# A change to a kernel

A Trainium2 kernel in raw Bass. Each change is traced through the code before it is run; then its result is given, and at the end why.

## The inputs

From the reference program:

~~~python
D_MODEL = 1024
BATCH = 1
SEQ = 1024
DEPTH = 2
DEC_BATCH = 8
DEC_SEQ = 8
PAST_LEN = 4096
PAGE_SIZE = 128
HEAD_DIM = 64
A_HEADS = 8
A_KV_HEADS = 2
A_GROUP = A_HEADS // A_KV_HEADS
A_WINDOW = 128
A_Q = A_HEADS * HEAD_DIM
A_KV = A_KV_HEADS * HEAD_DIM
B_WIDTH = D_MODEL // 2
CONV_WIDTH = 3
C_WIDTH = D_MODEL // 2
POOL_WINDOWS = (2, 4, 8, 16)
C_GROUPS = len(POOL_WINDOWS)
C_GROUP_WIDTH = C_WIDTH // C_GROUPS
POOL_MAX = max(POOL_WINDOWS)
D_HEADS = 8
D_QKV = D_HEADS * HEAD_DIM
D_BRANCHES = ((128, 1), (512, 4), (2048, 16))
D_WINDOW_MAX = max(w for w, _ in D_BRANCHES)
EVEN_IN = A_Q + 2 * A_KV + 3 * B_WIDTH
EVEN_MIX = A_Q + B_WIDTH
ODD_IN = C_WIDTH + 3 * D_QKV
ODD_MIX = C_WIDTH + D_QKV
D_MLP = 4 * D_MODEL
N_EVEN = (DEPTH + 1) // 2
N_ODD = DEPTH // 2
DEEPNORM_ALPHA = (2 * DEPTH) ** 0.25
DEEPNORM_BETA = (8 * DEPTH) ** -0.25
LN_EPS = 1e-5
kernel_name = "hybrid_swa_conv_pool_dilated_step"
~~~

The reference program's inputs, by name, type and shape:

~~~text
x_prompt: float32 [1, 1024, 1024]
x_sample: float32 [8, 8, 1024]
cache_a_k: float32 [1, 8, 128, 2, 64]
cache_a_v: float32 [1, 8, 128, 2, 64]
state_b_conv: float32 [1, 8, 2, 512]
state_c_pool: float32 [1, 8, 15, 512]
cache_d_k: float32 [1, 8, 2048, 8, 64]
cache_d_v: float32 [1, 8, 2048, 8, 64]
even_w_in: float32 [1, 1024, 2304]
even_b_in: float32 [1, 2304]
a_sinks: float32 [1, 8]
b_conv_w: float32 [1, 3, 512]
even_w_out: float32 [1, 1024, 1024]
even_b_out: float32 [1, 1024]
odd_w_in: float32 [1, 1024, 2048]
odd_b_in: float32 [1, 2048]
c_w_group: float32 [1, 4, 128, 128]
c_scale: float32 [1, 512]
odd_w_out: float32 [1, 1024, 1024]
odd_b_out: float32 [1, 1024]
mlp_w1: float32 [2, 1024, 4096]
mlp_w2: float32 [2, 4096, 1024]
ln1_g: float32 [2, 1024]
ln1_b: float32 [2, 1024]
ln2_g: float32 [2, 1024]
ln2_b: float32 [2, 1024]
~~~

## The kernel

This version passes the check below. Parts that the changes do not touch are left out, as marked.

~~~python
import numpy as np
import concourse.bass as bass
from concourse import mybir
from contextlib import ExitStack
P = 128
D_MODEL, SEQ, DEC_BATCH, DEC_SEQ = 1024, 1024, 8, 8
NS = DEC_BATCH * DEC_SEQ
NT = SEQ + NS
KC = D_MODEL // P
HD = 64
A_HEADS, A_WINDOW = 8, 128
B_WIDTH, CONV_W = 512, 3
# ... lines 13 to 18 left out
EPS = 1e-5
QSCALE = HD ** -0.5
NEG = -1.0e30
# ... lines 22 to 24 left out
N_TILES = 9
# ... lines 26 to 29 left out
NORM_ORDER = (0, 1, 2, 3, 4, 5, 8, 6, 7)
NORM_SUPER = (1, 9, 11, 19)
EVEN_IN, EVEN_OUT, MLP_TILES, ODD_IN, ODD_OUT = 18, 8, 64, 16, 8
T_EIN = 0
T_EOUT = T_EIN + EVEN_IN
T_MLP = (T_EOUT + EVEN_OUT, T_EOUT + EVEN_OUT + MLP_TILES + ODD_IN + ODD_OUT)
T_OIN = T_MLP[0] + MLP_TILES
T_OOUT = T_OIN + ODD_IN
# ... lines 38 to 40 left out
C_EBIN = 0
C_CONV = C_EBIN + EVEN_IN
C_OBIN = C_CONV + CONV_W * 4
C_CSCALE = C_OBIN + ODD_IN
C_LNG = C_CSCALE + 4
C_LNB = C_LNG + 3 * KC
N_COLS = C_LNB + 3 * KC
U_EIN = 0
U_EOUT = U_EIN + 3 * EVEN_IN
# ... lines 50 to 55 stand in the diff
LN_AT = {0: 7, 2: 8}
BACK_AT = {**{p: (1, (2 * p, 2 * p + 1)) for p in range(4)}, **{8 + p: (2, (2 * p, 2 * p + 1)) for p in range(4)}}
RESIDUAL_AT = {4: 0, 5: 1, 6: 2, 7: 3, 8: 4, 9: 5, 13: 8, 15: 6, 17: 7}
XS_IN, XS_MIX0, XS_LN0, XS_LN1, XS_MIX1, XS_LN2 = 0, 3, 9, 33, 57, 63
XS_LN = (XS_LN0, XS_LN1, XS_LN2)
NB_D = 10
KEYS_D = NB_D * P + NS
# ... lines 63 to 68 left out
def build(nc, io):
# ... lines 70 to 72 left out
    with ctx:
        place = [nc.sbuf_base + (-nc.sbuf_base) % 64]
        def at(name, shape, dtype, offset):
            return nc.alloc_sbuf_tensor_at(name, shape, dtype, offset=offset)
# ... lines 77 to 80 left out
        def small(name, shape):
            n = 4
            for s in shape[1:]:
                n *= s
            return at(name, shape, F32, room(n))
        R = KC * NT * 4
        o_xr, o_hr, o_xs = room(N_TILES * 4096), room(R), room(2 * R)
        o_ws, o_wr, o_scr = room(NSLOT * 8192), room(NRAW * 4096), room(18432)
        X = at("X", [P, KC, NT], F32, o_xr)
        XS = at("XS", [P, 2, KC, NT], F32R, o_xs)
# ... lines 91 to 94 left out
        XT = at("XT", [P, N_TILES, 1024], F32, o_xr)
        XR = at("XR", [P, 2, 384], F32, o_scr)
        TG = at("TG", [P, 2, 1024], F32, o_scr + 3072)
# ... lines 98 to 102 left out
        BAS = at("BAS", [P, 4, 192], F32, q + 8192)
# ... lines 104 to 112 left out
        BA = at("BA", [P, 2, 4, 256], F32, o_scr + 10240)
# ... lines 114 to 123 left out
        SMB = at("SMB", [P, 2, 2, SEQ], F32, o_xs)
        SML = at("SML", [P, 2, 2, SEQ // 2], F32, o_xs + 16384)
        KC0 = at("KC0", [P, 4, 512], F32, o_xs + 24576)
        KC1 = at("KC1", [P, 4, 512], F32, o_xs + 32768)
        KC2 = at("KC2", [P, 4, 256], F32, o_xs + 40960)
        VCD = at("VCD", [P, NB_D, 512], F32, o_xs + 45056)
        PTL = at("PTL", [P, 8, P], F32, o_xs + 65536)
# ... lines 131 to 136 left out
        IDN = small("IDN", [P, P])
        COLS = small("COLS", [P, N_COLS])
        SINK = small("SINK", [P, 12])
        RC = small("RC", [P, 4, 16])
        CS = small("CS", [P, 4, DEC_BATCH, 2 + DEC_SEQ])
        BCO = small("BCO", [P, 4, 2])
        o_kn = room(2048)
        KN = at("KN", [NS, 512], F32, o_kn)
        PK = at("PK", [P, 4, P], F32R, o_kn)
        VN = small("VN", [NS, 512])
        US = small("US", [P, 4, DEC_BATCH, POOL_HIST + DEC_SEQ])
        UO = small("UO", [P, 4, POOL_HIST])
# ... lines 149 to 154 stand in the diff
        NW = small("NW", [P, 2])
        NSINK = small("NSINK", [P, 12])
        MXS = small("MXS", [P, 3])
        MNA = small("MNA", [P, 2, 2])
        MND = small("MND", [P, 4, 2])
        SMU = small("SMU", [P, 4, 2])
        RDD = small("RDD", [P, 4, 2])
        SUS = small("SUS", [P, 1])
        RDS = small("RDS", [P, 1])
        MNS = small("MNS", [P, 4])
        DS = small("DS", [P, 4])
        ES = small("ES", [P, 4])
        SUM = small("SUM", [P, 4])
        RD = small("RD", [P, 4])
        GW = at("GW", [P, 4, P], F32, o_xr + R)
        SEL = small("SEL", [P, P])
        OS = small("OS", [P, P])
        assert place[0] <= nc.sbuf_top, (place[0], nc.sbuf_top)
        PS = ctx.enter_context(nc.psum_tensor("PS", [P, 8, 512], F32))
        def bank(b, n=512):
            return PS[:, b, 0:n]
        def sem(name):
            return ctx.enter_context(nc.semaphore(name))
        x_in = [sem(f"x_in{g}") for g in range(3)]
        x_in0b, x0_half, rc_in, gw_in = sem("x_in0b"), sem("x0_half"), sem("rc_in"), sem("gw_in")
# ... lines 180 to 185 stand in the diff
        states_in, qs_ready, bas_in, vca_in = sem("states_in"), sem("qs_ready"), sem("bas_in"), sem("vca_in")
        w_in = [sem(f"w_in{r}") for r in range(NRAW)]
        w_hi, w_split = sem("w_hi"), sem("w_split")
        p_mm, p_evac = sem("p_mm"), sem("p_evac")
        h_mm, h_evac, h_sq, hid_hi, hid_ready = sem("h_mm"), sem("h_evac"), sem("h_sq"), sem("hid_hi"), sem("hid_ready")
        x_hi, x_split, res_ready = sem("x_hi"), sem("x_split"), sem("res_ready")
        mv_ready, std_ready, rs_ready, zn_ready = sem("mv_ready"), sem("std_ready"), sem("rs_ready"), sem("zn_ready")
        bt_mm, b_evac, b_hi = sem("bt_mm"), sem("b_evac"), sem("b_hi")
        dve_link, vt_mm, vt_evac = sem("dve_link"), sem("vt_mm"), sem("vt_evac")
        kn_mm, kn_evac = sem("kn_mm"), sem("kn_evac")
        sa_mm, sa_min, sa_exp, sa_prob, pta_mm, pta_evac = (sem("sa_mm"), sem("sa_min"), sem("sa_exp"),
                                                            sem("sa_prob"), sem("pta_mm"), sem("pta_evac"))
        oa_mm, oa_evac = sem("oa_mm"), sem("oa_evac")
        th_in = [sem("th_in0"), sem("th_in1")]
        sd_mm, sd_min, sd_exp, sd_prob = sem("sd_mm"), sem("sd_min"), sem("sd_exp"), sem("sd_prob")
        pt_mm, pt_evac, od_mm, od_evac = sem("pt_mm"), sem("pt_evac"), sem("od_mm"), sem("od_evac")
        ks_in, vs_in, bs_in = [sem(f"ks_in{e}") for e in range(3)], sem("vs_in"), sem("bs_in")
        qbd_zero, qbd_ready, ss_mm, ss_taken = sem("qbd_zero"), sem("qbd_ready"), sem("ss_mm"), sem("ss_taken")
        bs_tail, ss_exp, rds_ready = sem("bs_tail"), sem("ss_exp"), sem("rds_ready")
        bco_ready, uo_ready, po_ready = sem("bco_ready"), sem("uo_ready"), sem("po_ready")
        copied, stored_a, stored_d, stored_y = sem("copied"), sem("stored_a"), sem("stored_d"), sem("stored_y")
        stored_s, y_hi, y_split = sem("stored_s"), sem("y_hi"), sem("y_split")
        def back_bank(k):
            return 2 + k % 2
        def high_by_vector(l, g):
            return l % 2 == 0 and g > 0
        def ring(l, g):
            return 2 if high_by_vector(l, g) else 4
# ... lines 214 to 219 stand in the diff
            q = [t in tiles for tiles in TILE_SETS].index(True)
            if t == N_TILES - 1:
                return ROW_BASE[R] + 16
            return ROW_BASE[R] + row_units(R, q)[-1][0] + 1
        def row_units(R, q):
            first = SET_UNIT[q] + (2 if R in NORM_SUPER and q == 4 else 0)
            return [(first + 2 * i + n, t, n) for i, t in enumerate(TILE_SETS[q]) for n in range(2)]
        def row_bank(q, t, n, lead):
            banks = SET_BANKS[q]
            if q == 0 and not lead:
                banks = (4, 5, 0, 1)
            return banks[2 * TILE_SETS[q].index(t) + n]
        def col(i, n=P):
            return COLS[0:n, i:i + 1]
# ... lines 234 to 279 left out
        def _(sp):
# ... lines 281 to 284 left out
            def weight_loop(i, t0, j):
                t = 8 * i + (t0 + j)
                sp.wait_ge(w_split, t - NRAW + 1)
                sp.dma_start(WR[:, (t0 + j) % NRAW, :],
                             io["w"][bass.ds(t, 1), :, :].rearrange("a p n -> (a p) n")).then_inc(w_in[(t0 + j) % NRAW], 16)
# ... lines 290 to 313 left out
            def rows_in(q):
                tiles = TILE_SETS[q]
                if len(tiles) == 1:
                    sp.dma_start(XT[0:NS, tiles[0], :], io["xt"][SEQ:NT, :]).then_inc(x0_in[q], 16)
# ... lines 318 to 321 left out
            sp.dma_start(TG[:, 0, :], io["rows"][0, :, :]).then_inc(tables_in, 16)
# ... lines 323 to 336 left out
            for e in range(2):
                sp.dma_start(TG[:, e, :], io["rows"][1 + e, :, :]).then_inc(tables_in, 16)
# ... lines 339 to 346 left out
            for e in range(2):
                sp.dma_start(TG[:, e, :], io["rows"][3 + e, :, :]).then_inc(tables_in, 16)
# ... lines 349 to 351 left out
            sp.dma_start(TG[:, 0, :], io["rows"][5, :, :]).then_inc(tables_in, 16)
# ... lines 353 to 355 left out
            sp.dma_start(io["spill"][:, 0:6, :], XT[:, 0:6, :]).then_inc(spilled, 16)
            sp.wait_ge(res_ready, 27)
            sp.dma_start(io["spill"][:, 6:9, :], XT[:, 6:9, :]).then_inc(spilled, 16)
# ... lines 359 to 416 left out
            for q, tiles in enumerate(TILE_SETS):
                t = slice(tiles[0], tiles[-1] + 1)
                sp.dma_start(XT[:, t, :], io["spill"][:, t, :]).then_inc(xr_in[q], 16)
            sp.wait_ge(pt_mm, turn["values", DEC_BATCH - 1] + 1)
            for e in range(2):
                sp.dma_start(TG[:, e, :], io["rows"][6 + e, :, :]).then_inc(tables_in, 16)
# ... lines 423 to 438 left out
            for e in range(2):
                sp.dma_start(TG[:, e, :], io["rows"][8 + e, :, :]).then_inc(tables_in, 16)
            for n, t in enumerate(NORM_ORDER):
                r = rows_of(t)
                sp.wait_ge(y_ready, n + 1)
                sp.dma_start(io["y"][t * P:t * P + r, :], XT[0:r, t, :]).then_inc(stored_y, 16)
            sp.wait_ge(stored_y, 16 * N_TILES)
# ... lines 446 to 449 left out
        def _(pool):
            def rest(slot, raw, hi):
                pool.wait_ge(w_hi, hi)
                pool.tensor_tensor(WS[:, slot, 1, :], WR[:, raw, :], WS[:, slot, 0, :].bitcast(F32),
                                   ALU.subtract).then_inc(w_split, 1)
            def one(t):
                rest(t % NSLOT, t % NRAW, t + 1)
            def ln_low(l, g, chunks):
                c0, gw = GROUP[g]
                for k in chunks:
                    pool.wait_ge(b_hi, 24 * l + 8 * g + k + 1)
                    pool.tensor_tensor(XS[:, 1, k, c0:c0 + gw], turned_back(l, g, k),
                                       XS[:, 0, k, c0:c0 + gw].bitcast(F32), ALU.subtract).then_inc(x_split, 1)
# ... lines 463 to 472 left out
            def mlp(l):
                t0 = T_MLP[l]
# ... lines 475 to 489 left out
        def _(act):
# ... lines 491 to 494 left out
            def split_high(stage, src, groups=(0, 1, 2), halves=(0, 1)):
                for g in groups:
# ... lines 497 to 501 left out
                    for h in halves:
# ... lines 503 to 505 left out
                        act.activation(XS[:, 0, k, c0:c0 + gw], src[:, k, c0:c0 + gw], ACT.Copy).then_inc(x_hi, 1)
# ... lines 507 to 514 left out
            def ln_back(l, g, chunks):
                c0, gw = GROUP[g]
                for k in chunks:
# ... lines 518 to 520 left out
                    act.activation(turned_back(l, g, k), bank(back_bank(k), gw), ACT.Identity,
                                   scale=col(C_LNG + KC * l + k), bias=col(C_LNB + KC * l + k)).then_inc(b_evac, 1)
                for k in chunks:
                    if not high_by_vector(l, g):
                        act.wait_ge(b_evac, 24 * l + 8 * g + k + 1)
                        act.activation(XS[:, 0, k, c0:c0 + gw], turned_back(l, g, k), ACT.Copy).then_inc(b_hi, 1)
            def ln_scale(l, p):
                n, t = 9 * l + p, NORM_ORDER[p]
                r = rows_of(t)
                act.wait_ge(rs_ready, n + 1)
                act.activation(XT[0:r, t, :], XT[0:r, t, :], ACT.Identity,
                               scale=RS[0:r, n % 2:n % 2 + 1], bias=NM[0:r, n % 2:n % 2 + 1]).then_inc(zn_ready, 1)
            def ln_root(l, p):
                n, r = 9 * l + p, rows_of(NORM_ORDER[p])
                act.wait_ge(mv_ready, n + 1)
                act.activation(SD[0:r, n % 2:n % 2 + 1], MV[0:r, n % 2, 1:2], ACT.Sqrt,
                               bias=EPSC[0:r, :]).then_inc(std_ready, 1)
# ... lines 538 to 559 left out
            def v_evac(n, g, dst, last):
                act.wait_ge(vt_mm, n + 1)
                b = PS[:, 4 + n % 2, 0:384].rearrange("p (t f) -> p t f", t=3)
                if g < 2:
                    act.activation(dst, b, ACT.Copy).then_inc(vt_evac, 1)
                else:
                    act.activation(dst, b[:, 0:2, :], ACT.Copy)
                    act.activation(last, b[0:NS, 2, :], ACT.Copy).then_inc(vt_evac, 1)
# ... lines 568 to 571 left out
            act.activation(KN[:, 0:P], PS[0:NS, 4, 0:P], ACT.Copy).then_inc(kn_evac, 1)
# ... lines 573 to 576 left out
            def a_exp(n):
# ... lines 578 to 580 left out
                for i in range(4):
                    ins = act.activation(SMA[:, i, 0:w], SMA[:, i, 0:w], ACT.Exp, scale=-1.0, bias=MNS[:, i:i + 1],
                                         accum_out=SUM[:, i:i + 1])
                ins.then_inc(sa_exp, 1)
            def a_turned(n):
# ... lines 586 to 590 left out
                if n < N_JOBS_A - 1:
                    act.activation(PTA[:, 0:4 * nk, :], src[:, 0:4 * nk, :], ACT.Copy).then_inc(pta_evac, 1)
                else:
                    act.activation(PTA[:, 0:4, :], src[:, 0:4, :], ACT.Copy)
                    act.activation(PTA[0:NS, 4:8, :], src[0:NS, 4:8, :], ACT.Copy).then_inc(pta_evac, 1)
            def a_out(n):
                pair, qb, w, nk, k0 = job_a(n)
                act.wait_ge(oa_mm, n + 1)
                if n < N_JOBS_A - 1:
                    act.activation(Y[:, 2 * pair:2 * pair + 2, qb * P:qb * P + P],
                                   PS[:, 4, 0:256].rearrange("p (c f) -> p c f", c=2), ACT.Copy).then_inc(oa_evac, 1)
# ... lines 602 to 615 left out
            def hidden_super(l, i, weave, copy):
                for g, (c0, gw) in enumerate(GROUP):
                    for j in range(4):
# ... lines 619 to 623 left out
                        act.activation(RT[:, u % 2, 0:gw], bank(4 + u % 2, gw), ACT.Relu).then_inc(h_evac, 1)
# ... lines 625 to 627 left out
                        act.activation(ST[:, u % 2, 0:gw], RT[:, u % 2, 0:gw], ACT.Square).then_inc(h_sq, 1)
                        act.wait_ge(h_sq, n + 1)
                        act.activation(HID[:, 0, j, c0:c0 + gw], ST[:, u % 2, 0:gw], ACT.Copy).then_inc(hid_hi, 1)
# ... lines 631 to 657 left out
            act.activation(KN[:, :], PS[0:NS, 3, :], ACT.Copy).then_inc(kn_evac, 1)
            def d_exp(m):
                w = P * (step_d(m)[1] + 1)
                for h in range(2):
                    act.wait_ge(sd_min, 2 * unit_base[m + 1] - 1 + h)
                    act.activation(probs_d(m)[:, h, 0:w], probs_d(m)[:, h, 0:w], ACT.Exp, scale=-1.0,
                                   bias=MND[:, m % 4, h:h + 1], accum_out=SMU[:, m % 4, h:h + 1]).then_inc(sd_exp, 1)
            def d_turned(m, e):
# ... lines 666 to 670 left out
                act.activation(turned_d(m)[:, i:i + n, :],
                               PS[:, turn_bank(k), 0:n * P].rearrange("p (b f) -> p b f", f=P), ACT.Copy).then_inc(pt_evac, 1)
            def q_block_diag(b):
                s = b % 2
                act.activation(QBD[0:HD, s, :, 0:DEC_SEQ], Y[0:HD, 4:8, SEQ + 8 * b:SEQ + 8 * b + 8], ACT.Copy)
                act.activation(QBD[HD:P, s, :, DEC_SEQ:2 * DEC_SEQ], Y[HD:P, 4:8, SEQ + 8 * b:SEQ + 8 * b + 8],
                               ACT.Copy).then_inc(qbd_ready, 1)
# ... lines 678 to 690 left out
            def s_scaled(b):
# ... lines 692 to 694 left out
                act.activation(OS[:, :], PS[:, turn_bank(k), 0:P], ACT.Copy, scale=RDS[:, 0:1]).then_inc(pt_evac, 1)
            def s_output(b):
# ... lines 697 to 700 left out
                act.activation(Y[HD:P, 4:8, SEQ + 8 * b:SEQ + 8 * b + 8], o[HD:P, :, DEC_SEQ:2 * DEC_SEQ], ACT.Copy)\
# ... lines 702 to 711 left out
            def mix_high(piece):
                k = slice(2 * piece, 2 * piece + 2)
                act.activation(XS[:, 0, k, 0:GROUP[0][1]], Y[:, k, 0:GROUP[0][1]], ACT.Copy).then_inc(y_hi, 1)
# ... lines 715 to 733 left out
            act.wait_ge(pt_mm, turn["s", DEC_BATCH - 1, 2] + 1)
            mix_high(0)
            mix_high(1)
            split_high(2, Y, (1,), (0,))
            new_tokens_step(STEPS_D)
            split_high(2, Y, (2,), (0,))
            act.wait_ge(od_evac, STEPS_D)
# ... lines 741 to 748 stand in the diff
            def link(ins):
                links[0] += 1
                ins.then_inc(dve_link, 1)
                dve.wait_ge(dve_link, links[0])
            def split_low(stage, src, groups=(0, 1, 2), halves=(0, 1)):
                for g in groups:
                    c0, gw = GROUP[g]
                    for h in halves:
                        k = slice(h * KC // 2, (h + 1) * KC // 2)
                        dve.wait_ge(x_hi, (2 * g + h, 6 + 3 * h + g, 11 + 3 * h + g)[stage] + 1)
                        ins = dve.tensor_tensor(XS[:, 1, k, c0:c0 + gw], src[:, k, c0:c0 + gw],
                                                XS[:, 0, k, c0:c0 + gw].bitcast(F32), ALU.subtract)
# ... lines 761 to 764 left out
            def w_high(t):
                dve.wait_ge(w_in[t % NRAW], 16 * (t // NRAW + 1))
                dve.tensor_copy(WS[:, t % NSLOT, 0, :], WR[:, t % NRAW, :]).then_inc(w_hi, 1)
# ... lines 768 to 770 left out
            def ln_weave(l, v):
                if v in LN_AT:
                    ln_stats(l, LN_AT[v])
                if v in BACK_AT and high_by_vector(l, BACK_AT[v][0]):
# ... lines 775 to 779 left out
                    for k in chunks:
# ... lines 781 to 783 left out
                        dve.tensor_tensor(XS[:, 1, k, c0:c0 + gw], turned_back(l, g, k),
                                          XS[:, 0, k, c0:c0 + gw].bitcast(F32), ALU.subtract).then_inc(x_split, 1)
            def ln_stats(l, p):
                n, t = 9 * l + p, NORM_ORDER[p]
                r, e = rows_of(t), slice(n % 2, n % 2 + 1)
                dve.wait_ge(r_evac, sums_of(NORM_SUPER[l], t))
                if n >= 2:
                    dve.wait_ge(zn_ready, min(n - 1, 27))
# ... lines 792 to 803 stand in the diff
                                              op0=ALU.add, op1=ALU.mult))
                link(dve.scalar_tensor_tensor(out=NW[0:r, e], in0=NW[0:r, e], scalar=-0.5, in1=RS[0:r, e],
# ... lines 806 to 817 stand in the diff
                dve.wait_ge(tables_in, 16 * (3, 6, 8)[l])
                link(dve.scalar_tensor_tensor(out=XT[0:r, t, :], in0=XT[0:r, t, :], scalar=ALPHA, in1=TG[0:r, 0, :],
                                              op0=ALU.mult, op1=ALU.mult))
                if l == 1:
                    dve.wait_ge(tables_used, 1)
                    dve.tensor_tensor(XT[0:r, t, :], XT[0:r, t, :], TG[0:r, 1, :], ALU.add).then_inc(res_ready, 1)
                else:
                    dve.scalar_tensor_tensor(out=XT[0:r, t, :], in0=TG[0:r, 1, :], scalar=ALPHA, in1=XT[0:r, t, :],
                                             op0=ALU.mult, op1=ALU.add).then_inc(res_ready, 1)
            def taken(u):
                return bank(6 + u % 2)
            w_high(0)
            dve.memset(EPSC[:, :], EPS)
            split_low(0, X, (0,), (0,))
            w_high(1)
            split_low(0, X, (0,), (1,))
            w_high(2)
            dve.wait_ge(cols_in, 32)
            def ein_evac(t, g, u):
                c0, gw = GROUP[g]
                ps = taken(u)[:, 0:gw]
                bias = col(C_EBIN + t)
                pw = gw - (NS if g == 2 else 0)
                dve.wait_ge(p_mm, u + 1)
                if t == 0:
                    dve.wait_ge(x_split, g + 1)
                    dve.tensor_scalar(KTA[:, c0:c0 + gw], ps, bias, None, ALU.add).then_inc(p_evac, 1)
                elif t == 1:
                    if g >= 2:
                        dve.wait_ge(vt_mm, g - 1)
                    dve.tensor_scalar(VT0[:, g % 2, 0:gw], ps, bias, None, ALU.add).then_inc(p_evac, 1)
                elif t < 6:
                    dve.tensor_scalar(Y[:, t - 2, c0:c0 + gw], ps, bias, -QSCALE, ALU.add, ALU.mult).then_inc(p_evac, 1)
                else:
                    j, kind = divmod(t - 6, 3)
                    if kind == 0:
                        dve.tensor_scalar(HT[:, c0:c0 + gw], ps, bias, None, ALU.add).then_inc(p_evac, 1)
                        dve.wait_ge(p_evac, u + 1)
                    elif kind == 1:
# ... lines 857 to 866 left out
                        for out, taps in parts:
                            link(dve.tensor_scalar(out, taps[0], col(C_CONV + j), None, ALU.mult))
                            for i in (1, 2):
                                ins = dve.scalar_tensor_tensor(out=out, in0=taps[i], scalar=col(C_CONV + 4 * i + j),
# ... lines 871 to 875 left out
                    else:
                        dve.scalar_tensor_tensor(out=Y[:, 4 + j, c0:c0 + gw], in0=ps, scalar=bias,
                                                 in1=CV[:, c0:c0 + gw], op0=ALU.add, op1=ALU.mult).then_inc(p_evac, 1)
            def a_bias(n):
# ... lines 880 to 890 left out
                for half in range(2):
                    for e in range(2):
                        i = 2 * half + e
                        head = 8 + i if sample else 4 * half + 2 * pair + e
                        bias = BAS[:, i, :] if sample else BA[:, half, 2 * pair + e, 256 - w:256]
                        ins = dve.tensor_tensor_reduce(out=SMA[:, i, 0:w], in0=s[:, i, 0:w], in1=bias, scale=1.0,
                                                       scalar=NSINK[:, head:head + 1], op0=ALU.add, op1=ALU.min,
                                                       accum_out=MNS[:, i:i + 1])
                link(ins)
                for half in range(2):
                    h0 = 8 + 2 * half if sample else 4 * half + 2 * pair
                    ins = dve.tensor_tensor(DS[:, 2 * half:2 * half + 2], SINK[:, h0:h0 + 2],
                                            MNS[:, 2 * half:2 * half + 2], ALU.add)
                ins.then_inc(sa_min, 1)
            def a_norm(n):
                pair, qb, w, nk, k0 = job_a(n)
                dve.wait_ge(sa_exp, n + 1)
                link(dve.tensor_tensor(SUM[:, :], SUM[:, :], ES[:, :], ALU.add))
                link(dve.reciprocal(RD[:, :], SUM[:, :]))
                for i in range(4):
                    ins = dve.tensor_scalar(SMA[:, i, 0:w], SMA[:, i, 0:w], RD[:, i:i + 1], None, ALU.mult)
# ... lines 912 to 916 left out
            for s in range(4):
                for g in range(3):
                    for j in range(4):
                        u = 12 * s + 4 * g + j
                        if u == 12:
                            dve.wait_ge(states_in, 16 * 8)
                            dve.wait_ge(x_split, 3)
                            link(dve.memset(CB[:, 0:2], 0.0))
                            link(dve.tensor_scalar(NSINK[:, :], SINK[:, :], -1.0, None, ALU.mult))
                        ein_evac(4 * s + j, g, u)
                        if g == 2:
                            w_high(4 * s + j + NSLOT)
                        if u == 1:
                            w_high(3)
# ... lines 931 to 937 left out
                        a_slot(u - 12)
            for g in range(3):
                for j in range(2):
                    u = 48 + 2 * g + j
                    ein_evac(16 + j, g, u)
                    if g == 2:
                        w_high(16 + j + NSLOT)
# ... lines 945 to 952 stand in the diff
            def pack(src, chunk):
                dve.tensor_copy(PK.rearrange("p k (e f) -> p k e f", e=2),
                                src[:, :, chunk:chunk + 4, SEQ:NT].rearrange("p e k f -> p k e f")).then_inc(packed, 1)
            def freed(base, k):
                dve.wait_ge(w_free, base + (k + 1))
            def norm_super(R, t0):
                l, base = NORM_SUPER.index(R), ROW_BASE[R]
                sums(base, R, 0)
                ln_stats(l, 0)
                ln_stats(l, 1)
                sums(base, R, 1)
                ln_stats(l, 2)
                ln_stats(l, 3)
# ... lines 966 to 989 stand in the diff
                    dve.wait_ge((xr_in if l else x0_in)[q], 16)
                    for t in tiles:
                        if l == 0:
                            r = rows_of(t)
                            dve.wait_ge(tables_in, 16)
                            dve.scalar_tensor_tensor(out=XT[0:r, t, :], in0=XT[0:r, t, :], scalar=ALPHA, in1=TG[0:r, 0, :],
                                                     op0=ALU.mult, op1=ALU.add).then_inc(res_ready, 1)
                    if l == 0:
                        dve.wait_ge(res_ready, (2, 4, 5, 7, 9)[q])
                    if q == 4:
                        for k in range(3):
                            freed(3 * R, k)
                            w_high((T_OOUT if l else T_EOUT) + NSLOT + k)
                    sums(ROW_BASE[R], R, q)
# ... lines 1004 to 1010 left out
                w_high((T_OOUT if l else T_EOUT) + NSLOT + 3)
                dve.wait_ge(x_split, (XS_MIX0, XS_MIX1)[l] + 6)
                pack(XS, 4)
            def hidden_low(l, i, weave):
                for g, (c0, gw) in enumerate(GROUP):
                    for j in range(4):
                        u = 4 * g + j
                        if weave is not None:
                            ln_weave(weave, 2 * u)
                        dve.wait_ge(hid_hi, 12 * i + (H_UNITS * l + u + 1))
                        dve.tensor_tensor(HID[:, 1, j, c0:c0 + gw], ST[:, u % 2, 0:gw],
                                          HID[:, 0, j, c0:c0 + gw].bitcast(F32), ALU.subtract).then_inc(hid_ready, 1)
                        if g == 2:
                            if weave is not None:
                                w_high(T_MLP[l] + j + NSLOT)
                            else:
                                w_high_loop(i, T_MLP[l] + j + NSLOT)
                        if weave is not None:
# ... lines 1029 to 1031 left out
            def down_super(l, i):
                R = 2 + 10 * l
                for q, tiles in enumerate(TILE_SETS):
# ... lines 1035 to 1038 left out
                    if q == 4:
                        for k in range(3):
                            freed(3 * i + 3 * R, k)
                            w_high_loop(i, T_MLP[l] + k + 2 * NSLOT)
                    sums(18 * i + ROW_BASE[R], R, q)
                w_high_loop(i, T_MLP[l] + 3 + 2 * NSLOT)
            def mlp(l):
                hidden_low(l, 0, 2 * l)
                down_super(l, 0)
                hidden_low(l, 1, None)
                with dve.Fori(1, N_HB - 1) as i:
                    down_super(l, i)
                    hidden_low(l, i + 1, None)
                if l == 0:
# ... lines 1053 to 1059 stand in the diff
            pack(XS, 0)
            dve.memset(XT[NS:P, N_TILES - 1, :], 0.0)
            out_first(0)
            norm_super(1, T_MLP[0])
            mlp(0)
            def oin_evac(s, g, j, u):
                c0, gw = GROUP[g]
                ps = taken(u)[:, 0:gw]
                bias = col(C_OBIN + 4 * s + j)
                dve.wait_ge(p_mm, u + 1)
                if s == 0:
                    dve.tensor_scalar(Y[:, 4 + j, c0:c0 + gw], ps, bias, -QSCALE, ALU.add, ALU.mult).then_inc(p_evac, 1)
                elif s == 1:
                    if g == 2:
                        dve.tensor_scalar(US[:, j, :, POOL_HIST:],
                                          ps[:, gw - NS:gw].rearrange("p (b i) -> p b i", b=DEC_BATCH), bias, None, ALU.add)
                        gw -= NS
                    dve.tensor_scalar(Y[:, j, c0:c0 + gw], ps[:, 0:gw], bias, None, ALU.add).then_inc(p_evac, 1)
                elif s == 2:
                    if g == 0 and j == 0:
                        dve.wait_ge(spilled, 32)
                    dve.tensor_scalar(KTD[:, j, c0:c0 + gw], ps, bias, None, ALU.add).then_inc(p_evac, 1)
                else:
                    dve.tensor_scalar(VT1[:, (4 * g + j) % 2, 0:gw], ps, bias, None, ALU.add).then_inc(p_evac, 1)
            def pooled_sums(c, part):
                u, src, dst, step = Y[:, c, 0:SEQ], PA, PB, 2
                if part == 0:
                    dve.tensor_copy(UO[:, c, :], Y[:, c, SEQ - POOL_HIST:SEQ]).then_inc(uo_ready, 1)
                    dve.tensor_copy(PA[:, 16:17], u[:, 0:1])
                    link(dve.tensor_tensor(PA[:, 17:16 + SEQ], u[:, 1:SEQ], u[:, 0:SEQ - 1], ALU.add))
                while step < POOL_WINDOWS[c]:
                    if (step > 2) == (part > 0):
                        link(dve.tensor_tensor(dst[:, 16:16 + SEQ], src[:, 16:16 + SEQ], src[:, 16 - step:16 - step + SEQ], ALU.add))
                    src, dst, step = dst, src, 2 * step
            def pooled(c):
# ... lines 1095 to 1110 left out
                dve.scalar_tensor_tensor(out=PO[:, SEQ:NT].rearrange("p (b i) -> p b i", b=DEC_BATCH),
                                         in0=src[:, :, POOL_HIST:], scalar=1.0 / w, in1=us[:, :, POOL_HIST:],
                                         op0=ALU.mult, op1=ALU.subtract).then_inc(po_ready, 1)
# ... lines 1114 to 1149 left out
            def d_scores(m):
# ... lines 1151 to 1157 left out
                for e, (k, nk) in enumerate(us):
                    u = unit_base[m] + e
                    dve.wait_ge(sd_mm, u + 1)
                    for h in range(2):
# ... lines 1162 to 1164 left out
                        dve.tensor_tensor_reduce(out=probs_d(m)[:, h, k * P:(k + nk) * P],
                                                 in0=bank(2 * (u % 2) + h, nk * P),
                                                 in1=TH[:, c % 2, h, SEQ - w + k * P:SEQ - w + (k + nk) * P],
                                                 scale=1.0, scalar=MNA[:, m // 2 % 2, h:h + 1] if e else -NEG,
                                                 op0=ALU.add, op1=ALU.min, accum_out=low).then_inc(sd_min, 1)
            def d_norm(m):
# ... lines 1171 to 1173 left out
                for h in range(2):
                    dve.tensor_scalar(probs_d(m)[:, h, 0:w], probs_d(m)[:, h, 0:w], RDD[:, m % 4, h:h + 1], None,
                                      ALU.mult).then_inc(sd_prob, 1)
            def d_output(m):
                c, qb = step_d(m)
                dve.wait_ge(od_mm, m + 1)
                dve.tensor_copy(Y[:, 4 + c, qb * P:qb * P + P], bank(7, P)).then_inc(od_evac, 1)
            def s_scores(b, e):
# ... lines 1182 to 1190 left out
                dve.tensor_tensor_reduce(out=SMS[:, k0:k1], in0=bank(6, k1 - k0), in1=BS[:, k0:k1], scale=1.0,
                                         scalar=MXS[:, e - 1:e] if e else -NEG, op0=ALU.add, op1=ALU.min,
                                         accum_out=MXS[:, e:e + 1]).then_inc(ss_taken, 1)
            def s_weight(b):
                dve.wait_ge(ss_exp, b + 1)
                dve.reciprocal(RDS[:, :], SUS[:, :]).then_inc(rds_ready, 1)
            dve.memset(QBD[:, :, :, :], 0.0).then_inc(qbd_zero, 1)
            def mix_low(piece):
                k = slice(2 * piece, 2 * piece + 2)
                dve.wait_ge(y_hi, piece + 1)
                ins = dve.tensor_tensor(XS[:, 1, k, 0:GROUP[0][1]], Y[:, k, 0:GROUP[0][1]],
                                        XS[:, 0, k, 0:GROUP[0][1]].bitcast(F32), ALU.subtract)
# ... lines 1203 to 1223 left out
            mix_low(0)
            dve.wait_ge(pt_mm, turn["values", DEC_BATCH - 1] + 1)
            mix_low(1)
            for j in range(2, 4):
                w_high(T_OOUT + j)
            split_low(2, Y, (1,), (0,))
# ... lines 1230 to 1235 stand in the diff
                c0, gw = cols
                n = 0
                for k in range(nk):
                    for k0, part, count in parts:
                        if k0 == k:
                            pe.wait_ge(part, count)
                    if middle is not None and k == nk // 2:
# ... lines 1243 to 1248 left out
            def unit(u, t, g, middle=None, parts=()):
# ... lines 1250 to 1253 left out
                product(bank(6 + u % 2), t % NSLOT, 0, KC, XS, GROUP[g], p_mm, parts, middle)
            def ln_back(l, g, chunks):
                for k in chunks:
                    n = 24 * l + 8 * g + k
                    if k == 0:
                        pe.wait_ge(zn_ready, 9 * l + 3 * g + 3)
                    if n >= 2:
                        pe.wait_ge(b_evac, n - 1)
                    for tt in range(3):
                        last = pe.transpose(PS[:, back_bank(k), tt * P:tt * P + P],
                                            XT[:, 3 * g + tt, k * P:k * P + P], IDN[:, :])
                    last.then_inc(bt_mm, 1)
            def ln_weave(l, v):
                if v in BACK_AT:
                    ln_back(l, *BACK_AT[v])
            def row_super(base, R, t0, w_base, src, chunk, ready, pack, hidden=None):
                norm = NORM_SUPER.index(R) if R in NORM_SUPER else None
                shift = 2 if norm is not None else 0
                for q, tiles in enumerate(TILE_SETS):
# ... lines 1273 to 1285 stand in the diff
                                    if b == 0:
                                        pe.wait_ge(r_evac, base - 1) if R else pe.wait_ge(p_evac, U_EOUT)
                                    elif b == 1 and R:
                                        pe.wait_ge(r_evac, base)
                                    elif hidden is not None and b in (4, 5):
                                        pe.wait_ge(h_evac, hidden + (b - 5))
                                    elif R == 10 and b == 4:
                                        pe.wait_ge(pt_evac, len(turn))
                                elif q == 1:
                                    if R == 10 and b == 7:
                                        pe.wait_ge(od_evac, STEPS_D)
                                    if b < 2:
                                        pe.wait_ge(r_evac, base + (v - 3 if R in (0, 1, 11) else v - 5))
                                elif q == 2:
                                    pe.wait_ge(r_evac, base + (v - 5))
                                elif q == 3:
                                    pe.wait_ge(r_evac, base + (v - 5))
                                else:
                                    pe.wait_ge(r_evac, base + (v - 3 - shift))
                            x = slice(t * P, t * P + P)
                            if t < N_TILES - 1:
                                pairs = [(src[:, e, chunk + k, x], f) for e, f in ((0, 0), (0, 1), (1, 0))]
                            else:
                                pairs = [(PK[:, k, :], f) for f in (0, 1)]
                            for i, (rows, f) in enumerate(pairs):
                                last = pe.matmul(bank(b), rows, WS[:, (t0 + k) % NSLOT, f, 512 * n:512 * n + 512],
# ... lines 1312 to 1318 stand in the diff
                        for n in range(2):
                            pe.matmul(bank(4 + n), SEL[:, :], XT[:, N_TILES - 1, 512 * n:512 * n + 512],
                                      start=True, stop=True).then_inc(r_mm, 1)
            def v_transpose(n, src, gw):
                if n >= 2:
                    pe.wait_ge(vt_evac, n - 1)
# ... lines 1325 to 1341 left out
            def a_scores(n):
# ... lines 1343 to 1347 left out
                if n < N_JOBS_A - 1:
                    for e in range(2):
                        for half in range(2):
                            rows = slice(half * HD, half * HD + HD)
# ... lines 1352 to 1428 left out
            def out_projection(l, t0, xs):
                for s in range(2):
# ... lines 1431 to 1435 left out
                    R = 10 * l + s
                    row_super(ROW_BASE[R], R, t0 + 4 * s, 0, XS, 4 * s, ready, R + 1)
            def hidden_super(l, i, weave):
                t0 = T_MLP[l]
                for g in range(3):
                    if weave is not None:
                        pe.wait_ge(x_split, XS_LN[2 * l] + 8 * (g + 1))
                        if g == 0:
                            pe.wait_ge(r_evac, ROW_BASE[1 + 10 * l] + 16)
                    for j in range(4):
                        u = 4 * g + j
                        n = 12 * i + (H_UNITS * l + u)
                        if g == 0:
                            pe.wait_ge(w_split, 8 * i + (t0 + j + 1))
# ... lines 1450 to 1478 left out
            pe.wait_ge(r_evac, ROW_BASE[10])
# ... lines 1480 to 1734 left out
~~~

## The check

Each version is built for the chip and then run in the instruction-level simulator with its race detector on. The run must end, and the outputs must be finite and agree with the reference within bounds. A version can fail by a data race, a semaphore race, a deadlock, NaN or inf, wrong values, a read of memory that it has not written, or a refusal by the build. The simulator fills memory that was never written with NaN and refuses most reads of bytes that still belong to an earlier tile.

## Change 1, to the kernel above

~~~diff
--- before.py
+++ after.py
@@ -50,6 +50,7 @@
 U_OIN = U_EOUT
 U_OOUT = U_OIN + 3 * ODD_IN + 12
 H_UNITS = 12 * N_HB
+BY_SCALAR = (1, 2, 3, 4, 5, 6, 7)
 ROW_BASE = [0]
 for _r in range(20):
     ROW_BASE.append(ROW_BASE[-1] + (20 if _r in NORM_SUPER else 18))
@@ -149,6 +150,10 @@
         BNS = small("BNS", [P, 12])
         MV = small("MV", [P, 2, 2])
         NM = small("NM", [P, 2])
+        NMU = small("NMU", [P, 2])
+        VV = small("VV", [P, 2])
+        SQ = small("SQ", [P, 2])
+        JK = at("JK", [P, 1024], F32, o_xs)
         EPSC = small("EPSC", [P, 1])
         SD = small("SD", [P, 2])
         RS = small("RS", [P, 2])
@@ -180,6 +185,7 @@
         xr_in = [sem(f"xr_in{q}") for q in range(5)]
         x0_in = [sem(f"x0_in{q}") for q in range(5)]
         tables_in, tables_used, y_ready = sem("tables_in"), sem("tables_used"), sem("y_ready")
+        sum_ready, mean_ready = sem("sum_ready"), sem("mean_ready")
         r_mm, r_evac, w_free, packed = sem("r_mm"), sem("r_evac"), sem("w_free"), sem("packed")
         spilled = sem("spilled")
         ident_in, cols_in, kct_in, biasa_in = sem("ident_in"), sem("cols_in"), sem("kct_in"), sem("biasa_in")
@@ -214,6 +220,8 @@
         def turned_back(l, g, k):
             c = k % ring(l, g)
             return XR[:, c, 0:GROUP[g][1]] if c < 2 else RT[:, c - 2, 0:GROUP[g][1]]
+        def n_by_vector(p):
+            return sum(i not in BY_SCALAR for i in range(p))
         def rows_of(t):
             return NS if t == N_TILES - 1 else P
         def sums_of(R, t):
@@ -741,8 +749,29 @@
             act.wait_ge(pt_evac, len(turn))
             split_high(2, Y, (0, 1, 2), (1,))
             mlp(1, "cache_d_v", "d_vs")
+            def last_stats(p):
+                n, t = 27 + p, NORM_ORDER[p]
+                r, e = rows_of(t), slice(n % 2, n % 2 + 1)
+                i = BY_SCALAR.index(p)
+                act.wait_ge(r_evac, sums_of(19, t))
+                if p >= 2:
+                    act.wait_ge(y_ready, p - 1)
+                act.activation(JK[0:r, :], XT[0:r, t, :], ACT.Identity, scale=-1.0 / D_MODEL, accum_out=NMU[0:r, e])\
+                   .then_inc(sum_ready, 1)
+                act.wait_ge(sum_ready, 2 * i + 1)
+                act.activation(JK[0:r, :], XT[0:r, t, :], ACT.Square, bias=NMU[0:r, e], accum_out=SQ[0:r, e])\
+                   .then_inc(sum_ready, 1)
+                act.wait_ge(sum_ready, 2 * i + 2)
+                act.activation(VV[0:r, e], SQ[0:r, e], ACT.Copy, scale=1.0 / D_MODEL).then_inc(mean_ready, 1)
+                act.wait_ge(mean_ready, i + 1)
+                act.activation(SD[0:r, e], VV[0:r, e], ACT.Sqrt, bias=EPSC[0:r, :]).then_inc(std_ready, 1)
+            def last_root(p):
+                n, r = 27 + p, rows_of(NORM_ORDER[p])
+                e = slice(n % 2, n % 2 + 1)
+                act.wait_ge(mv_ready, 27 + n_by_vector(p) + 1)
+                act.activation(SD[0:r, e], MV[0:r, n % 2, 1:2], ACT.Sqrt, bias=EPSC[0:r, :]).then_inc(std_ready, 1)
             for p in range(9):
-                ln_root(3, p)
+                (last_stats if p in BY_SCALAR else last_root)(p)
         @block.vector
         def _(dve):
             links = [0]
@@ -792,12 +821,6 @@
                 dve.bn_stats(BNS[0:r, 0:6], XT[0:r, t, 0:512])
                 link(dve.bn_stats(BNS[0:r, 6:12], XT[0:r, t, 512:1024]))
                 dve.bn_aggr(MV[0:r, n % 2, :], BNS[0:r, :]).then_inc(mv_ready, 1)
-                if l == 3:
-                    if p == 0:
-                        dve.wait_ge(tables_in, 16 * 10)
-                    dve.wait_ge(mv_ready, n + 1)
-                    link(dve.scalar_tensor_tensor(out=XT[0:r, t, :], in0=XT[0:r, t, :], scalar=MV[0:r, n % 2, 0:1],
-                                                  in1=TG[0:r, 0, :], op0=ALU.subtract, op1=ALU.mult))
                 dve.wait_ge(std_ready, n + 1)
                 link(dve.reciprocal(RS[0:r, e], SD[0:r, e]))
                 link(dve.scalar_tensor_tensor(out=NW[0:r, e], in0=MV[0:r, n % 2, 1:2], scalar=EPS, in1=RS[0:r, e],
@@ -806,12 +829,37 @@
                                               op0=ALU.mult, op1=ALU.mult))
                 link(dve.scalar_tensor_tensor(out=RS[0:r, e], in0=NW[0:r, e], scalar=1.5, in1=RS[0:r, e],
                                               op0=ALU.add, op1=ALU.mult))
-                if l < 3:
-                    dve.scalar_tensor_tensor(out=NM[0:r, e], in0=MV[0:r, n % 2, 0:1], scalar=-1.0, in1=RS[0:r, e],
-                                             op0=ALU.mult, op1=ALU.mult).then_inc(rs_ready, 1)
+                dve.scalar_tensor_tensor(out=NM[0:r, e], in0=MV[0:r, n % 2, 0:1], scalar=-1.0, in1=RS[0:r, e],
+                                         op0=ALU.mult, op1=ALU.mult).then_inc(rs_ready, 1)
+            def last_norm(p):
+                n, t = 27 + p, NORM_ORDER[p]
+                r, e = rows_of(t), slice(n % 2, n % 2 + 1)
+                if p in BY_SCALAR:
+                    mean, var, op = NMU[0:r, e], VV[0:r, e], ALU.add
+                    dve.wait_ge(mean_ready, BY_SCALAR.index(p) + 1)
                 else:
-                    dve.scalar_tensor_tensor(out=XT[0:r, t, :], in0=XT[0:r, t, :], scalar=RS[0:r, e], in1=TG[0:r, 1, :],
-                                             op0=ALU.mult, op1=ALU.add).then_inc(y_ready, 1)
+                    mean, var, op = MV[0:r, n % 2, 0:1], MV[0:r, n % 2, 1:2], ALU.subtract
+                    dve.wait_ge(r_evac, sums_of(19, t))
+                    dve.wait_ge(zn_ready, 27)
+                    dve.bn_stats(BNS[0:r, 0:6], XT[0:r, t, 0:512])
+                    link(dve.bn_stats(BNS[0:r, 6:12], XT[0:r, t, 512:1024]))
+                    dve.bn_aggr(MV[0:r, n % 2, :], BNS[0:r, :]).then_inc(mv_ready, 1)
+                    dve.wait_ge(mv_ready, 27 + n_by_vector(p) + 1)
+                if p == 0:
+                    dve.wait_ge(tables_in, 16 * 10)
+                if p in BY_SCALAR:
+                    dve.wait_ge(std_ready, n + 1)
+                link(dve.scalar_tensor_tensor(out=XT[0:r, t, :], in0=XT[0:r, t, :], scalar=mean,
+                                              in1=TG[0:r, 0, :], op0=op, op1=ALU.mult))
+                dve.wait_ge(std_ready, n + 1)
+                link(dve.reciprocal(RS[0:r, e], SD[0:r, e]))
+                link(dve.scalar_tensor_tensor(out=NW[0:r, e], in0=var, scalar=EPS, in1=RS[0:r, e], op0=ALU.add, op1=ALU.mult))
+                link(dve.scalar_tensor_tensor(out=NW[0:r, e], in0=NW[0:r, e], scalar=-0.5, in1=RS[0:r, e],
+                                              op0=ALU.mult, op1=ALU.mult))
+                link(dve.scalar_tensor_tensor(out=RS[0:r, e], in0=NW[0:r, e], scalar=1.5, in1=RS[0:r, e],
+                                              op0=ALU.add, op1=ALU.mult))
+                dve.scalar_tensor_tensor(out=XT[0:r, t, :], in0=XT[0:r, t, :], scalar=RS[0:r, e], in1=TG[0:r, 1, :],
+                                         op0=ALU.mult, op1=ALU.add).then_inc(y_ready, 1)
             def ln_residual(l, t):
                 r = rows_of(t)
                 dve.wait_ge(bt_mm, 24 * l + 8 * (t // 3) + 8)
@@ -945,8 +993,10 @@
                     a_slot(u - 12)
                     if g and j:
                         split_low(1, Y, (g - 1,), (0,))
-            def sums(base, R, q, add=True):
+            def sums(base, R, q, only=None):
                 for v, t, n in row_units(R, q):
+                    if only not in (None, t):
+                        continue
                     dve.wait_ge(r_mm, base + (v + 1))
                     dve.tensor_tensor(XT[:, t, 512 * n:512 * n + 512], XT[:, t, 512 * n:512 * n + 512],
                                       bank(row_bank(q, t, n, R not in (0, 1, 11))), ALU.add).then_inc(r_evac, 1)
@@ -966,24 +1016,19 @@
                 sums(base, R, 2)
                 sums(base, R, 3)
                 ln_stats(l, 4)
-                if t0 is not None:
-                    freed(3 * R, 0)
-                    w_high(t0)
+                freed(3 * R, 0)
+                w_high(t0)
                 ln_stats(l, 5)
-                if t0 is not None:
-                    freed(3 * R, 1)
-                    w_high(t0 + 1)
+                freed(3 * R, 1)
+                w_high(t0 + 1)
                 for n in range(2):
                     dve.wait_ge(r_mm, base + 15 + n)
                     dve.tensor_copy(XT[:, N_TILES - 1, 512 * n:512 * n + 512], bank(4 + n)).then_inc(r_evac, 1)
-                if t0 is not None:
-                    freed(3 * R, 2)
-                    w_high(t0 + 2)
+                freed(3 * R, 2)
+                w_high(t0 + 2)
                 sums(base, R, 4)
-                if t0 is not None:
-                    w_high(t0 + 3)
-                for p in range(6, 7 if l < 3 else 9):
-                    ln_stats(l, p)
+                w_high(t0 + 3)
+                ln_stats(l, 6)
             def out_first(l):
                 R = 10 * l
                 for q, tiles in enumerate(TILE_SETS):
@@ -1053,7 +1098,8 @@
                     dve.wait_ge(tables_in, 16 * 5)
                     dve.scalar_tensor_tensor(out=TG[:, 1, :], in0=TG[:, 1, :], scalar=ALPHA, in1=TG[:, 0, :],
                                              op0=ALU.mult, op1=ALU.add).then_inc(tables_used, 1)
-                norm_super(9 + 10 * l, None if l else T_OIN)
+                if l == 0:
+                    norm_super(9, T_OIN)
             split_low(1, Y, (2,), (0,))
             dve.wait_ge(stored_a, 16 * 18)
             dve.wait_ge(x_split, XS_MIX0 + 3)
@@ -1230,6 +1276,22 @@
             out_first(1)
             norm_super(11, T_MLP[1])
             mlp(1)
+            base = ROW_BASE[19]
+            sums(base, 19, 0)
+            last_norm(0)
+            last_norm(1)
+            for q, t, p in ((1, 2, 2), (1, 3, 3), (2, 8, None), (3, 4, 4), (3, 5, 5)):
+                sums(base, 19, q, t)
+                if p is not None:
+                    last_norm(p)
+            for n in range(2):
+                dve.wait_ge(r_mm, base + 15 + n)
+                dve.tensor_copy(XT[:, N_TILES - 1, 512 * n:512 * n + 512], bank(4 + n)).then_inc(r_evac, 1)
+            last_norm(6)
+            sums(base, 19, 4, 6)
+            last_norm(7)
+            sums(base, 19, 4, 7)
+            last_norm(8)
         @block.tensor
         def _(pe):
             def product(out, slot, off, nk, src, cols, done, parts=(), middle=None):
@@ -1273,13 +1335,15 @@
                     ready(q)
                     if q == 2:
                         pe.wait_ge(packed, pack)
-                    for k in range(4):
+                    tail = norm == 3 and q > 0
+                    for k, units in [(k, [u]) for u in row_units(R, q) for k in range(4)] if tail else \
+                            [(k, row_units(R, q)) for k in range(4)]:
                         if q == 0:
                             pe.wait_ge(w_split, w_base + (t0 + k + 1))
                         if norm is not None and norm < 3 and (q, k) in ((3, 1), (3, 2), (3, 3), (4, 0)):
                             p = 0 if q == 3 and k == 1 else 1 if k == 2 else 2 if k == 3 else 3
                             ln_back(norm, 0, (2 * p, 2 * p + 1))
-                        for v, t, n in row_units(R, q):
+                        for v, t, n in units:
                             b = row_bank(q, t, n, R not in (0, 1, 11))
                             if k == 0:
                                 if q == 0:
@@ -1312,7 +1376,7 @@
                                                  start=(k == 0 and i == 0), stop=(k == 3 and i == len(pairs) - 1))
                             if k == 3:
                                 last.then_inc(r_mm, 1)
-                        if q == 4 and k < 3:
+                        if q == 4 and k < 3 and not tail:
                             last.then_inc(w_free, 1)
                     if norm is not None and q == 3:
                         pe.wait_ge(r_evac, base + 10)
~~~

### Trace

1. The diff, in order.
 - `BY_SCALAR` = tiles p 1..7 of the last norm.
 - New SBUF: `NMU`, `VV`, `SQ` [P,2], and `JK` [P,1024] over `o_xs`.
 - New semaphores `sum_ready`, `mean_ready`; helper `n_by_vector`.
 - ScalarE: `last_stats`/`last_root` replace `ln_root(3, p)`; they touch `JK`, `NMU`, `SQ`, `VV`, `SD`, `std_ready`.
 - VectorE: the `l == 3` arms leave `ln_stats`; `last_norm` is added, with `mv_ready`, `mean_ready`, `std_ready`, `y_ready`.
 - `sums` gains `only`, a filter by tile; `norm_super` loses its `t0 is None` paths; super 19 gets its own sequence after `mlp(1)`.
 - TensorE: for super 19 with q > 0 the loop runs unit by unit instead of k by k, and `w_free` is not raised there.

2. `JK` storage. `JK` covers 4096 bytes from `o_xs`, so `XS[:, 0, 0, 0:1024]`. Can the last MLP still be reading `XS`? ScalarE first writes `JK` in `last_stats(1)`, after `act.wait_ge(r_evac, sums_of(19, t))`. That `r_evac` follows an `r_mm` wait on VectorE, and the Trainium skill states that matmuls start and complete in program order, so the hidden-layer matmuls issued before super 19 are done. Successive writes of `JK` are parted by the `sum_ready` waits 2i+1 and 2i+2. This closes.

3. First reads of the new names. `NMU` and `SQ` are written by `accum_out` before they are read, with `sum_ready` waited between; `VV` is written before `mean_ready` rises. `Square` with a [P,1] bias, and `Copy` with a constant scale, are within what an ACTIVATE takes per the Trainium skill's ScalarE page. On VectorE the operands are all in SBUF. `VV` = mean square of (x − mean), and `NMU` = −mean used with `ALU.add`, so the arithmetic is right.

4. Slot reuse. p and p−2 share slot n % 2. `act.wait_ge(y_ready, p - 1)` means norms 0..p−2 are finished, so `NMU`, `VV`, `SD` of the slot are free. For p = 1, slot 0 of `SD` was last read in norm 2, p = 8, long before super 19. For p = 8, `last_root` waits `mv_ready` 27 + `n_by_vector(8)` + 1 = 27 + 1 + 1 = 29; VectorE raises 28 at p = 0 and 29 at p = 8. `std_ready` is raised once per p in order, so n + 1 = 28 .. 36 agrees. These counts close.

5. TensorE for super 19. With `tail`, units v run in order, each with k 0..3, then `r_mm` rises: same order of increments as before. All weights were awaited at q = 0. The skipped `w_free` increments had a reader only in `freed(3 * R, k)` of `norm_super` under `t0 is not None`, which super 19 never took. No suspicion is left there.

6. Order of `r_evac` in super 19 on VectorE. Its unit numbers: `SET_UNIT` is not printed, but the lists `(2, 4, 5, 7, 9)[q]`, the wait `r_evac, base + 10` after q = 3, and `base + 15 + n` for the `SEL` products fit set starts 0, 4, 8, 10 and, with the shift of two, 16. The new code names the tiles: set 1 holds 2 and 3, set 2 holds 8, set 3 holds 4 and 5, set 4 holds 6 and 7.
 - `sums(base, 19, 0)`: `r_evac` reaches base+4.
 - `last_norm(0)`: `sums_of(19, 0)` = base+4, met. `mv_ready` 28 lets ScalarE run `last_root(0)`. Done, `y_ready` = 1.
 - `last_norm(1)`: waits `mean_ready` 1. ScalarE `last_stats(1)` waits base+4, met, and raises it. Done, `y_ready` = 2.
 - `sums(base, 19, 1, 2)`: only the units with t = 2, that is v = 4 and 5, so `r_evac` = base+6.
 - `last_norm(2)`: waits `mean_ready`, `BY_SCALAR.index(2) + 1` = 2.

7. Question: does ScalarE reach that second `mean_ready` with `r_evac` at base+6? `last_stats(2)` has t = 2 and begins with `act.wait_ge(r_evac, sums_of(19, t))`. The function ends with
 `return ROW_BASE[R] + row_units(R, q)[-1][0] + 1`.
 `row_units(19, 1)` = [(4,2,0), (5,2,1), (6,3,0), (7,3,1)]. Its last element is unit 7, whichever tile t is asked for. So `sums_of(19, 2)` = base + 8. The count is per tile set, not per tile.

8. Can `r_evac` go from base+6 to base+8 otherwise? Units 6 and 7 belong to t = 3 and are added by `sums(base, 19, 1, 3)`, which stands after `last_norm(2)` in the VectorE stream. The remaining increments of `r_evac` for super 19 come from `sums` and the two runs of the `tensor_copy` line, all on VectorE, all later. VectorE stands at `mean_ready >= 2`; ScalarE stands at `r_evac >= base+8`. Each waits for what the other would do next. TensorE and the stores cannot help: the `y` stores only wait on `y_ready`.

9. Does the old arrangement show why this line was harmless? Before, `sums(base, R, 1)` added all of set 1 and only then ran `ln_stats(l, 2)`, so base+8 was met. The new split by tile changes that while `sums_of` is untouched by the diff; its context lines show only the `def` moved. Would the same recur later? For p = 4, base+14 is awaited after only t = 4 is added (base+12), and for p = 7 the set-4 total base+20 after base+18. Tile 8 returns base+16, met after the copies.

10. Weighing. Buffers, slots and counts of the new semaphores hold. The one fault is a closed wait cycle between VectorE in `last_norm(2)` and ScalarE in `last_stats(2)`; it depends on no timing, since the value awaited cannot be produced. It should come at the third tile of the final norm, after everything earlier has run. The forecast is a run that stops with both engines waiting.

Verdict before the run: it deadlocks (chance of passing: 3 in 100).

### Result

The version deadlocked.

~~~text
DeadlockException: Deadlock detected!
simulate(): machine quiescent with 40 timeline(s) still parked — deadlock:
  core 0 I-14295: parked on SemWait { wait: SyncWait { sync_type: semaphore, id: 123, ant_name: Some("r_evac"), wait_mode: sem_ge_imm, wait_value: Some(355), wait_reg: None }, receive_overhead_ns: 29 }
  core 0 I-14313
~~~

## Trying a fix

Steps 7 to 9 found this fault. `ROW_BASE[19]` is 348, so ScalarE would need 356 for tile 2 against 354 raised. The printed 355 is TensorE's `base + (v - 5)` at unit 12, stuck behind the same halt; the message is cut before the other waits.

~~~diff
--- before.py
+++ after.py
@@ -229,5 +229,5 @@
             if t == N_TILES - 1:
                 return ROW_BASE[R] + 16
-            return ROW_BASE[R] + row_units(R, q)[-1][0] + 1
+            return ROW_BASE[R] + max(v for v, u, n in row_units(R, q) if u == t) + 1
         def row_units(R, q):
             first = SET_UNIT[q] + (2 if R in NORM_SUPER and q == 4 else 0)
~~~

The waits for tiles 2, 4 and 6 become base+6, base+12 and base+18, exactly what VectorE has raised before each `last_norm`; tiles 3, 5 and 7 keep the set totals, and tile 8 keeps base+16. Earlier norms still wait for both halves of their own tile. The risk is a left-out user of `sums_of` that leaned on the set total, or a race in the new ScalarE path that the deadlock hid. Both look small. Chance of passing: 88 in 100.

The patched version passed the check.

The pass confirms that the set-wide wait target was the fault and that nothing behind it fails the check; the patched version was not run on a chip. It cures the fault and adds no order: `last_stats` now waits for its own tile's two halves, and the split by tile stays. Adding the whole set before `last_norm(2)`, and likewise before `last_norm(4)` and `last_norm(7)`, would also break the cycle, but gives up that split. That no left-out line leans on the set total was a guess.

## Why change 1 failed

A wait must be satisfiable by increments that do not lie behind it; the rule follows from the order of each engine's stream. Before the change VectorE added a whole set before it took that set's statistics, so the set total was already reached. On a chip the awaited semaphore values would never arrive either, and the Trainium skill's hang page lists unsatisfiable waits as a cause of hangs; not run.

The trace in hindsight. The forecast was right. Step 7 decided it, with step 8 closing the cycle. The unit starts that step 6 inferred from the unprinted `SET_UNIT` agree with the counts, and the later cases in step 9 hold too.

One loose phrase, in step 9: "its context lines show only the `def` moved". The `def sums_of` line is unchanged context; only its line number shifted, because of the lines added above it. Step 2 takes the hidden-layer matmuls to precede super 19, which rests on TensorE lines left out; the patched version's pass supports it in the simulator.

To carry over. When work done per set is split per tile, recheck every wait target that was derived from the set's last unit: the increments it needs must not stand, on the engine that raises them, behind a wait that only the waiting engine's later work can meet.
